# A change to a kernel

A Trainium2 kernel in Tile. Each change is traced through the code before it is run; then its result is given, and at the end why.

## The inputs

From the reference program:

~~~python
D_MODEL = 1024
BATCH = 1
SEQ = 1024
DEPTH = 1
MEM_TOKENS = 256
N_MEM_HEADS = 4
DH_MEM = 128
MEM_WIDTH = N_MEM_HEADS * DH_MEM
N_DIFF_HEADS = 8
DH_DIFF = 64
DIFF_Q_WIDTH = N_DIFF_HEADS * 2 * DH_DIFF
DIFF_V_WIDTH = N_DIFF_HEADS * 2 * DH_DIFF
Q_BLOCK = 128
POOL_WINDOWS = (2, 4, 8, 16)
POOL_GROUPS = len(POOL_WINDOWS)
POOL_GROUP_WIDTH = 128
POOL_WIDTH = POOL_GROUPS * POOL_GROUP_WIDTH
N_BRANCHES = 3
IN_COLS = 2 * DIFF_Q_WIDTH + DIFF_V_WIDTH + POOL_WIDTH + MEM_WIDTH + N_BRANCHES * D_MODEL
D_FF = 2816
CONV_WIDTH = 3
NORM_EPS = 1e-6
kernel_name = "hybrid_diffattn_pool_memxattn_convffn"
_drawn_inputs = setup_inputs
def setup_inputs(seed: int = 0) -> dict:
    key = jax.random.key(seed)
    ks = jax.random.split(key, 24)
    def nrm(k, shape, scale):
        return jax.random.normal(k, shape, jnp.float32) * scale
    def gain(k, n):
        return 1.0 + nrm(k, (DEPTH, n), 0.05)
    return {
        "x": nrm(ks[0], (BATCH, SEQ, D_MODEL), 1.0),
        "mem": nrm(ks[1], (BATCH, MEM_TOKENS, D_MODEL), 1.0),
        "norm_mix_pre": gain(ks[2], D_MODEL),
        "w_in": nrm(ks[3], (DEPTH, D_MODEL, IN_COLS), D_MODEL ** -0.5),
        "lambda_q1": nrm(ks[4], (DEPTH, DH_DIFF), 0.1),
        "lambda_k1": nrm(ks[5], (DEPTH, DH_DIFF), 0.1),
        "lambda_q2": nrm(ks[6], (DEPTH, DH_DIFF), 0.1),
        "lambda_k2": nrm(ks[7], (DEPTH, DH_DIFF), 0.1),
        "subln_g": gain(ks[8], 2 * DH_DIFF),
        "w_attn_branch": nrm(ks[9], (DEPTH, DIFF_V_WIDTH, D_MODEL), DIFF_V_WIDTH ** -0.5),
        "pool_w": nrm(ks[10], (DEPTH, POOL_GROUPS, POOL_GROUP_WIDTH, POOL_GROUP_WIDTH), POOL_GROUP_WIDTH ** -0.5),
        "pool_scale": gain(ks[11], POOL_WIDTH),
        "w_pool_branch": nrm(ks[12], (DEPTH, POOL_WIDTH, D_MODEL), POOL_WIDTH ** -0.5),
        "norm_mem": gain(ks[13], D_MODEL),
        "w_mem_kv": nrm(ks[14], (DEPTH, D_MODEL, 2 * MEM_WIDTH), D_MODEL ** -0.5),
        "w_mem_branch": nrm(ks[15], (DEPTH, MEM_WIDTH, D_MODEL), MEM_WIDTH ** -0.5),
        "w_out": nrm(ks[16], (DEPTH, D_MODEL, D_MODEL), D_MODEL ** -0.5),
        "norm_mix_post": gain(ks[17], D_MODEL),
        "norm_ffn_pre": gain(ks[18], D_MODEL),
        "w_up": nrm(ks[19], (DEPTH, D_MODEL, 2 * D_FF), D_MODEL ** -0.5),
        "conv_w": nrm(ks[20], (DEPTH, CONV_WIDTH, 2 * D_FF), CONV_WIDTH ** -0.5),
        "conv_b": nrm(ks[21], (DEPTH, 2 * D_FF), 0.02),
        "w_down": nrm(ks[22], (DEPTH, D_FF, D_MODEL), D_FF ** -0.5),
        "norm_ffn_post": gain(ks[23], D_MODEL),
    }
def setup_inputs(seed=0):
    import zlib
    import numpy as np
    out = dict(_drawn_inputs(seed))
    spreads = {}
    factors = {'lambda_k1': 17.188,
     'lambda_q2': 20.771,
     'norm_mem': 8.0,
     'conv_b': 3.316,
     'subln_g': 8.0,
     'pool_scale': 8.0}
    for name, (base, spread) in spreads.items():
        noise = np.random.default_rng([zlib.crc32(name.encode()), seed]).standard_normal(out[name].shape)
        drawn = base * np.exp(spread * noise) if base else spread * noise
        out[name] = __import__('jax').numpy.asarray(drawn.astype(out[name].dtype))
    for name, factor in factors.items():
        out[name] = (out[name] * factor).astype(out[name].dtype)
    return out
~~~

## The kernel

This version passes the check below. Parts that the changes do not touch are left out, as marked.

~~~python
from contextlib import ExitStack, nullcontext
import concourse.bass as bass
import concourse.tile as tile
from concourse import mybir
from concourse.masks import make_identity
from concourse._compat import with_exitstack
F32 = mybir.dt.float32
F32R = mybir.dt.float32r
I32 = mybir.dt.int32
AF = mybir.ActivationFunctionType
ALU = mybir.AluOpType
AX = mybir.AxisListType
P = 128
D = 1024
S = 1024
KT = D // P
H4 = KT // 2
H = 512
NM = 256
NH = 8
# ... lines 21 to 23 left out
CH = CT // 2
# ... lines 25 to 33 left out
C_G = 4096
# ... lines 35 to 43 left out
):
# ... lines 45 to 48 left out
    w_attn_branch = w_attn_branch[0]
# ... lines 50 to 58 left out
    const = ctx.enter_context(tc.tile_pool(name="const", bufs=1, side="left"))
    pad = ctx.enter_context(tc.tile_pool(name="pad", bufs=1, side="right"))
    nc.gpsimd.memset(pad.tile([P, PAD], F32, name="pad"), 0.0)
    small = ctx.enter_context(tc.tile_pool(name="small", bufs=6, side="left"))
    dram = ctx.enter_context(tc.tile_pool(name="dram", bufs=1, space=bass.MemoryType.DRAM))
    wst = ctx.enter_context(tc.tile_pool(name="wst", bufs=2, side="left"))
# ... lines 65 to 67 left out
    def bank(shape=(P, H), name="b1"):
        return ps1.tile(list(shape), F32, tag="b1", name=name)
    def pbank(shape=(P, H), name="pj"):
        return ps0.tile(list(shape), F32, tag="pj", name=name)
    def bank2(shape=(P, 2 * H), name="b2"):
        return ps2.tile(list(shape), F32, tag="b2", name=name)
    def split(hi, lo, src, scale=None):
# ... lines 75 to 85 left out
    def mm3(o, ah, al, bh, bl, first, last, onto=False):
        nc.tensor.matmul(o, ah, bh, start=first, stop=False, skip_group_check=onto)
        nc.tensor.matmul(o, ah, bl, start=False, stop=False, skip_group_check=onto)
        return nc.tensor.matmul(o, al, bh, start=False, stop=last, skip_group_check=onto)
# ... lines 90 to 104 left out
    def rstd_batch(srcs, junks, n=D):
        m = len(srcs)
        st = small.tile([P, 5, m], F32, tag="sb%d" % m, name="sb", bufs={1: 4, 2: 2, 4: 1}[m])
        for j, (src, junk) in enumerate(zip(srcs, junks)):
            nc.scalar.activation(out=junk, in_=src, func=AF.Square, accum_out=st[:, 0, j:j + 1])
        return rstd_rest(st, n)
    def rstd_rest(st, n=D):
# ... lines 112 to 117 left out
    def rstd_of(src, junk, n=D):
# ... lines 119 to 130 left out
    def transpose_split(xn, dst_h, dst_l, col):
        for g4 in range(2):
            pt = bank((P, 4, P), "pt")
            for j in range(4):
                k = 4 * g4 + j
                last = nc.tensor.transpose(pt[:, j, :], xn[:, k * P:(k + 1) * P], ident)
# ... lines 137 to 141 left out
        w = wst.tile([P, 2, H4, P], F32R, tag=("wh", "wl")[pages[0] % 2], name="wpage")
# ... lines 143 to 159 left out
        after = marks.pop("ahead", None)
# ... lines 161 to 186 left out
    marks = {}
    def six(raws, ss, op, gv, p2, between):
        a11, _, _, a22 = weight_sums(raws, ss)
# ... lines 190 to 217 left out
    ident = const.tile([P, P], F32, name="ident")
# ... lines 219 to 264 left out
    sum_d = dram.tile([NH, S], F32, name="sum_d")
    r_d = dram.tile([NH, S], F32, name="r_d")
# ... lines 267 to 275 left out
    def wsplit(src, shape, raw=None):
        if isinstance(raw, tuple):
            return raw
        raw = wload(src, shape) if raw is None else raw
        hi = wst.tile(shape, F32R, tag="wh", name="wh")
        lo = wst.tile(shape, F32R, tag="wl", name="wl")
        return hi, lo, split(hi, lo, raw)
    def chunk(w, c0, n=P):
        return w[:, c0:c0 + n].rearrange("(k p) c -> p k c", p=P)
# ... lines 285 to 288 left out
    with tc.tile_pool(name="kvm", reuse_waits="tile", bufs=1, side="right") as kvp:
# ... lines 290 to 293 left out
        with tc.tile_pool(name="pa", reuse_waits="tile", bufs=2, side="right") as pa, \
                tc.tile_pool(name="rawm", bufs=1, side="left") as rawp:
# ... lines 296 to 334 left out
            gm = pa.tile([P, 64], F32, name="gm", bufs=1)
            dve = nc.vector.tensor_copy(out=gm[:, 0:KT], in_=pg)
            order = {"act": table, "dve": dve}
# ... lines 338 to 340 left out
            def square(src, acc):
# ... lines 342 to 344 left out
            for i in range(2):
                both = bank2((P, KT, P), "pt2") if i else None
                for g4 in range(2):
                    pt = both[:, 4 * g4:4 * g4 + 4] if i else bank((P, 4, P), "pt")
# ... lines 349 to 354 left out
            def gained(i, g4, act):
                ks, ts, pt = slice(4 * g4, 4 * g4 + 4), slice(i * P, (i + 1) * P), turned[i, g4]
# ... lines 357 to 364 left out
            st = small.tile([P, 5, 2], F32, tag="sb2", name="sb", bufs=2)
# ... lines 366 to 395 left out
            def norms(names):
                st = sts["now"]
                v, y, root, t = [st[:, j, :] for j in (1, 2, 3, 4)]
                on("act", lambda: nc.scalar.activation(
                    out=root, in_=st[:, 0, :], func=AF.Sqrt, scale=1.0 / D, bias=epsilon))
                on("dve", lambda: nc.vector.tensor_scalar(
                    out=v, in0=st[:, 0, :], scalar1=-0.5 / D, scalar2=-0.5 * EPS, op0=ALU.mult, op1=ALU.add))
                on("dve", lambda: nc.vector.reciprocal(out=y, in_=root))
                if len(names) == 1:
                    on("dve", lambda: nc.vector.scalar_tensor_tensor(
                        out=t, in0=y, scalar=v, in1=y, op0=ALU.mult, op1=ALU.mult))
                else:
                    on("dve", lambda: nc.vector.tensor_tensor(out=t, in0=y, in1=y, op=ALU.mult))
                    on("dve", lambda: nc.vector.tensor_tensor(out=t, in0=t, in1=v, op=ALU.mult))
                on("dve", lambda: nc.vector.scalar_tensor_tensor(
                    out=y, in0=t, scalar=1.5, in1=y, op0=ALU.add, op1=ALU.mult))
                for j, n in enumerate(names):
                    rts[n] = y[:, j:j + 1]
# ... lines 414 to 463 left out
                hi = wst.tile([P, KT, P], F32R, tag="wh", name="wh")
                lo = wst.tile([P, KT, P], F32R, tag="wl", name="wl")
# ... lines 466 to 544 left out
        opool = ostack.enter_context(tc.tile_pool(name="omT", reuse_waits="tile", bufs=1, side="left"))
# ... lines 546 to 548 left out
        with tc.tile_pool(name="xa", reuse_waits="tile", bufs=2, side="right") as xa:
# ... lines 550 to 568 left out
            def pool_in(g, i):
                if i == 0:
                    us[g] = wsplit(chunk(w_in, C_U + g * P), [P, KT, P], ahead.pop("u", None))[:2]
                wh, wl = us[g]
# ... lines 573 to 577 left out
            es, pts = {}, {}
            def softmax(j, i, t2):
                _, qh, ql = qs[j]
                if t2 == 0:
                    es[j, i] = xa.tile([P, 4, NM], F32, name="e")
# ... lines 583 to 600 left out
            def turn(j, i):
# ... lines 602 to 604 left out
                for k in range(2):
                    pt = bank((P, 4, P), "ptx")
# ... lines 607 to 620 left out
            for j in range(MH):
                stages = []
# ... lines 623 to 630 left out
                fillers = [lambda i=i: pool_in(j, i) for i in range(2)]
                if j + 1 < MH:
                    fillers += [lambda i=i: query(j + 1, i) for i in range(2)]
                for n, k in enumerate(range(3 * j, min(3 * j + 3, CH))):
                    fillers.insert(2 * n + 1, lambda k=k: down_combinations(k))
                weave(stages, fillers)
            turn(*lag)
            weigh(*lag)
    gstack = ExitStack()
    gq = gstack.enter_context(tc.tile_pool(name="gq", reuse_waits="tile", bufs=2, side="right"))
    rstack = ExitStack()
    grp = rstack.enter_context(tc.tile_pool(name="grp", reuse_waits="tile", bufs=1, side="right"))
    ypool = bstack.enter_context(tc.tile_pool(name="ypT", reuse_waits="tile", bufs=1, side="right"))
    yph = [ypool.tile([P, S], F32R, name="yph%d" % j) for j in range(4)]
    ypl = [ypool.tile([P, S], F32R, name="ypl%d" % j) for j in range(4)]
    gt = bstack.enter_context(tc.tile_pool(name="gt", reuse_waits="tile", bufs=2, side="right"))
    def branch(b, dt):
        wb, yh, yl = ((w_mem_branch, omh, oml), (w_pool_branch, yph, ypl))[b]
        bh, bl, _ = wsplit(wb[:, dt * P:(dt + 1) * P].rearrange("(k p) c -> p k c", p=P), [P, 4, P])
        y = gt.tile([P, S], F32, name="y")
        for i in range(2):
            hs = slice(i * H, (i + 1) * H)
            pb = pbank(name="pb")
            for k in range(4):
                mm3(pb, bh[:, k, :], bl[:, k, :], yh[k][:, hs], yl[k][:, hs], k == 0, k == 3)
            nc.scalar.activation(out=y[:, hs], in_=pb, func=AF.Copy)
        nc.sync.dma_start(out=branch_d[b][dt], in_=y)
    with tc.tile_pool(name="plp", reuse_waits="tile", bufs=2, side="right") as plp:
# ... lines 659 to 666 left out
        def pool_group(g):
            w = 2 << g
            u = gq.tile([P, S], F32, tag="t", name="u")
            nc.sync.dma_start(out=u, in_=u_d[g])
            cur = u
            step = 1
            while step < w:
                nxt = plp.tile([P, S], F32, tag="sh", name="sh")
                nc.vector.tensor_copy(out=nxt[:, 0:step], in_=cur[:, 0:step])
                nc.vector.tensor_tensor(
                    out=nxt[:, step:], in0=cur[:, step:], in1=cur[:, 0:S - step], op=ALU.add)
                cur = nxt
                step *= 2
            head = small.tile([P, 16], F32, tag="head", name="head", bufs=2)
            nc.vector.tensor_tensor(out=head[:, 0:w], in0=cur[:, 0:w], in1=inv[:, 0:w], op=ALU.mult)
            nc.vector.scalar_tensor_tensor(
                out=cur[:, w:], in0=cur[:, w:], scalar=1.0 / w, in1=u[:, w:],
                op0=ALU.mult, op1=ALU.subtract)
            nc.vector.tensor_tensor(out=cur[:, 0:w], in0=head[:, 0:w], in1=u[:, 0:w], op=ALU.subtract)
            ph = plp.tile([P, S], F32R, name="ph")
            pl = plp.tile([P, S], F32R, name="pl")
            split(ph, pl, cur)
            for i in range(2):
                hs = slice(i * H, (i + 1) * H)
                py = bank(name="py")
                mm3(py, pwh[:, g, :], pwl[:, g, :], ph[:, hs], pl[:, hs], True, True)
                split(yph[g][:, hs], ypl[g][:, hs], py, scale=cols[:, 0, 44 + g:45 + g])
# ... lines 694 to 699 left out
    ostack.close()
    tstack = ExitStack()
    hcp = tstack.enter_context(tc.tile_pool(name="hc", reuse_waits="tile", bufs=1, side="left"))
    hops = {n: hcp.tile([P, 2, H4, H], F32R, name="h" + n) for n in ("T1", "T2", "T3", "T4")}
    def hop(n, k):
        if n in hops:
            return hops[n][:, 0, k, :], hops[n][:, 1, k, :]
        i, k = int(n[2]) - 1, k + H4 * (int(n[1]) - 1)
        return hTh[i][:, k, :], hTl[i][:, k, :]
    def stream_combinations(k):
        f2 = [gq.tile([P, 2, H], F32, tag="t", name="f") for _ in range(2)]
# ... lines 711 to 715 left out
        for n, o, x0, x1 in (("T1", b12, b12, b11), ("T2", b22, b22, b12), ("T3", b11, b22, b11),
                             ("T4", b21, b21, b22)):
            nc.vector.tensor_tensor(out=o, in0=x0, in1=x1, op=ALU.subtract)
# ... lines 719 to 723 left out
    bstack.close()
    with tc.tile_pool(name="gp", reuse_waits="tile", bufs=2, side="right") as gp_:
        for dt in range(0, KT, 2):
            mix = None
            for b in (1, 0):
                raws = []
                for e in range(2):
                    w = (grp if e else wst).tile([P, KT, P], F32, tag="raw", name="rawg", bufs=2 - e)
                    nc.sync.dma_start(out=w, in_=chunk(w_in, C_G + (2 - b) * D + (dt + e) * P))
                    raws.append(w)
                y = gp_.tile([P, 2, S], F32, tag="y", name="y")
                nc.sync.dma_start(out=y, in_=branch_d[b][dt:dt + 2].rearrange("e p s -> p e s"))
                g = gp_.tile([P, 2, S], F32, tag="g", name="g", bufs=3)
                s12, s43 = [gq.tile([P, 2, H4, P], F32, tag="t", name="s") for _ in range(2)]
# ... lines 738 to 745 left out
        warm = small.tile([P, 1], F32, tag="sm", name="warm")
        with tc.issue_after(sigmoid.ins):
# ... lines 748 to 757 left out
        vd = [bank2(name="vd") for _ in range(2)]
        va = [vd[t // 2][:, t % 2 * H:(t % 2 + 1) * H] for t in range(4)]
        vb = [pbank(name="ve") for _ in range(2)] + [bank(name="ve") for _ in range(2)]
# ... lines 761 to 763 left out
        def value_product(name, ws, acc, fresh, behind=None):
            for k in range(4):
                page = wst.tile([P, 2, H], F32R, tag=("wh", "wl")[pages[0] % 2], name="vpage")
                pages[0] += 1
                hi, lo = split2(page[:, 0], page[:, 1], ws[k])
                if k == 0 and behind:
                    with tc.issue_after(hi.ins), tc.issue_after(lo.ins):
                        behind()
                bh, bl = hop(name, k)
                for t in TS:
                    ts = slice(t * P, (t + 1) * P)
                    mm3(acc[t], bh[:, ts], bl[:, ts], page[:, 0], page[:, 1], fresh and k == 0, k == 3,
                        onto=not fresh)
        def key_weights(h):
            raw = wst.tile([P, KT, P], F32, tag="raw", name="rawk", bufs=2)
            with tc.issue_after(loads["v"].ins):
                nc.sync.dma_start(out=raw, in_=chunk(w_in, C_K + h * P))
            for e in range(2):
                page = wst.tile([P, 2, H4, P], F32R, tag=("wh", "wl")[pages[0] % 2], name="kpage")
                pages[0] += 1
                ks = slice(e * H4, (e + 1) * H4)
                split(page[:, 0], page[:, 1], raw[:, ks])
                nc.sync.dma_start(out=wk_d[h, :, :, ks], in_=page.bitcast(F32))
# ... lines 787 to 791 left out
        def value_out(t, f, src):
            nout[0] += 1
            if nout[0] in (9, 11):
                tag = "yg"[nout[0] // 11]
                vouts.append(gp_.tile([P, 2, 2, H], F32R, tag=tag, name="vout", bufs=3 if tag == "g" else 2))
            hl = (vouts[(nout[0] - 9) // 2][:, nout[0] % 2] if 9 <= nout[0] < 13 else
                  gq.tile([P, 2, H], F32R, tag="t", name="vhl") if nout[0] > 8 or nout[0] % 3 else
                  grp.tile([P, 2, H], F32R, tag="raw", name="vhl"))
            split(hl[:, 0], hl[:, 1], src)
# ... lines 801 to 805 left out
        for t in TS:
            nc.scalar.activation(out=vtmp[:, t], in_=va[t], func=AF.Copy)
# ... lines 808 to 810 left out
        value_combination(A11, A21, A11, ALU.subtract)
# ... lines 812 to 821 left out
        for t in TS:
            nc.scalar.activation(out=vtmp[:, t], in_=va[t], func=AF.Copy)
        value_combination(A12, A12, A11, ALU.subtract)
        value_combination(A11, A22, A11, ALU.subtract)
        vt2 = vblock(*A21)
        for t in TS:
            nc.scalar.activation(out=vt2[t], in_=vb[t], func=AF.Copy)
# ... lines 829 to 843 left out
        def channels(c0, ss=None, g=None, late=None):
            raws = []
            for e in range(2):
                w = (grp if e else wst).tile([P, KT, P], F32, tag="raw", name="rawq", bufs=2 - e)
                nc.sync.dma_start(out=w, in_=chunk(w_in, c0 + e * P))
                raws.append(w)
            g = g or gp_.tile([P, 2, S], F32, tag="g", name="gq", bufs=3)
            if ss is None:
                s12, s43 = [gq.tile([P, 2, H4, P], F32, tag="t", name="s") for _ in range(2)]
                ss = (s12[:, 0], s12[:, 1], s43[:, 0], s43[:, 1])
            seven(raws, ss, hop, g, late)
            return g
        def split_heads(g, dst, scale=None):
            for e in range(2):
                hl = gp_.tile([P, 2, S], F32R, tag="y", name="hl")
                split(hl[:, 0], hl[:, 1], g[:, e], scale=scale)
                nc.sync.dma_start(out=dst[e], in_=hl.bitcast(F32))
        ss = gp_.tile([P, 4, H4, P], F32, tag="y", name="ss")
        split_heads(channels(C_K, ss=[ss[:, j] for j in range(4)]), k_d)
        marks["ahead"] = marks["c22"]
        for h in range(0, NH, 2):
            split_heads(channels(h * P), q_d[h:h + 2], -0.125)
        for dt in (2, 4):
            g = channels(C_G + dt * P)
            nc.sync.dma_start(out=gate_d[dt:dt + 2].rearrange("e p s -> p e s"), in_=g)
        ss = gp_.tile([P, 4, H4, P], F32, tag="g", name="ss", bufs=3)
        g01 = [gq.tile([P, S], F32, tag="t", name="g01") for _ in range(2)]
        late = []
        channels(C_G, ss=[ss[:, j] for j in range(4)], g=g01, late=late)
        ready = {6: wsplit(chunk(w_in, C_G + 6 * P), [P, KT, P])}
        with tc.issue_after(ready[6][2].ins):
# ... lines 875 to 884 stand in the diff
    nc.gpsimd.affine_select(out=bias, in_=bias, compare_op=ALU.is_ge, fill=-NEG, base=896,
                            pattern=[[-1, 1152]], channel_multiplier=1)
    def head_bias(h):
        biases[h] = ap_.tile([P, 1152], F32, tag="hbias", name="hbias", bufs=2)
        nc.scalar.activation(out=biases[h], in_=bias, func=AF.Copy, scale=2.0 ** -(h + 1))
    ones = ap_.tile([P, P], F32R, name="ones", bufs=1)
    nc.gpsimd.memset(ones.bitcast(F32), 1.0)
    vtiles, last = {}, {}
    def values(h):
        v = vpool.tile([P, 2, KT, P], F32R, tag="v", name="v")
        vtiles[h] = v[:, 0], v[:, 1]
        for e in range(2):
            with tc.issue_after(last["load"].ins):
                nc.sync.dma_start(out=v[:, e].bitcast(F32), in_=v_d[h, :, e])
            yield
    qts, kts = {}, {}
    def queries(h, i):
        qts[h, i] = q = qkp.tile([P, 2, 2, H], F32R, tag="q", name="q", bufs=2)
        for c in range(2):
            for r in range(2):
                last["load"] = nc.sync.dma_start(out=q[r * 64:r * 64 + 64, :, c, :].bitcast(F32),
                                                 in_=q_d[h, c * 64:c * 64 + 64, :, i * H:(i + 1) * H])
    def key_tiles(h):
        return [qkp.tile([P, S], F32R, tag="ks%d%d" % (c, h % 2), name="ks%d" % c) for c in range(2)]
    def load_keys(h):
        for c in range(2):
            for e in range(2):
                r = 64 * (c ^ e)
                last["load"] = nc.sync.dma_start(out=kts[h][c][r:r + 64, :].bitcast(F32),
                                                 in_=k_d[h, c * 64:c * 64 + 64, e])
    def head_keys(h):
        wh, wl = [wst.tile([P, KT, P], F32R, tag=t, name=t) for t in ("wh", "wl")]
        with tc.issue_after(last["keys"].ins):
            for e, w in enumerate((wh, wl)):
                nc.sync.dma_start(out=w.bitcast(F32), in_=wk_d[h, :, e])
        ks = key_tiles(h)
        for i in range(2):
            hs = slice(i * H, (i + 1) * H)
            pq = pbank(name="pqk")
            for k in range(KT):
                if k == H4:
                    yield
                mm3(pq, wh[:, k, :], wl[:, k, :], hTh[i][:, k, :], hTl[i][:, k, :], k == 0, k == KT - 1)
            tmp = gq.tile([P, 2, H], F32R, tag="t", name="ktmp")
            split(tmp[:, 0, :], tmp[:, 1, :], pq)
            for c in range(2):
                for e in range(2):
                    r = 64 * (c ^ e)
                    nc.sync.dma_start(out=ks[c][r:r + 64, hs].bitcast(F32),
                                      in_=tmp[c * 64:c * 64 + 64, e, :].bitcast(F32))
            if i == 1:
                kts[h] = ks
            yield
    def gate(dt):
        with tc.issue_after(last["load"].ins):
            wh, wl, _ = ready.pop(dt) if dt in ready else wsplit(chunk(w_in, C_G + dt * P), [P, KT, P])
        for i in range(2):
            pg = pbank(name="pg0")
            for k in range(KT):
                if k in (2, 4, 6):
                    yield
                with tc.issue_after(last["scores"].ins) if "scores" in last else nullcontext():
                    last["gate"] = mm3(pg, wh[:, k, :], wl[:, k, :], hTh[i][:, k, :], hTl[i][:, k, :],
                                       k == 0, k == KT - 1)
            g = gq.tile([P, H], F32, tag="t", name="g0")
            nc.scalar.activation(out=g, in_=pg, func=AF.Copy)
            nc.gpsimd.dma_start(out=gate_d[dt][:, i * H:(i + 1) * H], in_=g)
            yield
    zts, ats, pns, exps, ends = {}, {}, {}, {}, {}
    biases = {}
    sums = ap_.tile([P, NH, KT], F32, name="sums", bufs=1)
    def scores(h, b, u):
        ks = kts[h]
# ... lines 958 to 962 left out
        ts = slice((t % 4) * P, (t % 4 + 1) * P)
        mx = small.tile([P, 2], F32, tag="mx", name="mx")
        sm = small.tile([P, 1], F32, tag="sm", name="sm")
# ... lines 966 to 968 left out
        for c in range(2):
            pss = bank2(name="pss2")
            for i in range(parts):
                keys = ks[c][:, i * m:(i + 1) * m]
                for j in range(2):
                    last["scores"] = nc.tensor.matmul(pss[:, i * H:i * H + m], q[:, j, c, ts], keys,
                                                      start=(j == 0), stop=(j == 1))
            z = ap_.tile([P, S], F32, tag="z%d" % c, name="z", bufs=3 - c)
# ... lines 977 to 981 left out
            z2.append(z)
            nc.scalar.activation(out=z[:, 0:n], in_=z[:, 0:n], func=AF.Exp, scale=-1.0,
                                 bias=mx[:, c:c + 1], accum_out=sm if c else sums[:, h, t:t + 1])
        exps[h, b, u] = z2, mx, sm
        if b == 3 and u == 1:
            kts.pop(h)
    def combine(h, b, u):
        z2, mx, sm = exps.pop((h, b, u))
# ... lines 990 to 992 left out
        nc.vector.scalar_tensor_tensor(
            out=mx[:, 0:1], in0=mx[:, 1:2], scalar=sums[:, h, t:t + 1], in1=nlam, op0=ALU.mult, op1=ALU.mult)
        last["combine"] = nc.vector.scalar_tensor_tensor(
# ... lines 996 to 998 left out
    def turn_weights(h, b):
        zs = [zts.pop((h, b, u)) for u in range(2)]
        ats[h, b] = []
        for k2 in range(b + 1):
            at = [ap_.tile([P, 4 * P], F32R, tag="aT", name="aT%d" % j, bufs=9) for j in range(2)]
            pt = bank((P, 4 * P), "pta")
            todo = [(kk, u) for kk in range(2) for u in range(2) if (k2, kk, u) != (b, 1, 0)]
            for j, (kk, u) in enumerate(todo):
                k = 2 * k2 + kk
                nc.tensor.transpose(pt[:, j * P:(j + 1) * P], zs[u][:, k * P:(k + 1) * P], ident)
            n = len(todo) * P
            split(at[0][:, 0:n], at[1][:, 0:n], pt[:, 0:n])
            ats[h, b].append(at)
    def weigh_values(h, b):
        at = ats.pop((h, b))
        vh, vl = vtiles[h]
        bs = slice(b * 2 * P, (b + 1) * 2 * P)
        po = bank((P, 2 * P), "poa")
        parts = [(k, slice(0, 2 * P), at[k // 2], slice((k % 2) * 2 * P, (k % 2 + 1) * 2 * P))
                 for k in range(2 * b + 1)]
        terms = [(part, i, j) for part in parts for i, j in ((0, 0), (0, 1), (1, 0))]
        last = (2 * b + 1, slice(P, 2 * P), at[b], slice(2 * P, 3 * P))
        terms[1:1] = [(last, i, j) for i, j in ((0, 0), (0, 1), (1, 0))]
        for n, ((k, qs, w, ws), i, j) in enumerate(terms):
            ends["poa"] = nc.tensor.matmul(po[:, qs], (vh, vl)[i][:, k, :], w[j][:, ws], start=(n == 0), stop=(n == len(terms) - 1))
        ao = ap_.tile([P, 2 * P], F32, tag="ao", name="ao", bufs=2)
        nc.scalar.activation(out=ao, in_=po, func=AF.Copy)
        sq = ap_.tile([P, 2 * P], F32, tag="sq", name="sq", bufs=1)
# ... lines 1027 to 1033 stand in the diff
            vtiles.pop(h)
    def head_norm(h, b):
        sqs = pns.pop((h, b))
        pn = bank((P, 2 * P), "pn")
        for j in range(2):
            nc.tensor.matmul(pn, ones, sqs[j], start=(j == 0), stop=(j == 1))
        srow = ap_.tile([1, 2 * P], F32, tag="srow", name="srow", bufs=2)
# ... lines 1041 to 1058 stand in the diff
        nc.vector.reciprocal(out=st[:, 3, :], in_=st[:, 3, :])
        for _ in range(2):
            nc.vector.tensor_tensor(out=st[:, 0, :], in0=st[:, 0, :], in1=st[:, 3, :], op=ALU.mult)
        nc.vector.tensor_scalar(out=st[:, 0, :], in0=st[:, 0, :], scalar1=64.0 / P, scalar2=64.0 * EPS,
# ... lines 1063 to 1069 stand in the diff
    kts[1] = key_tiles(1)
    queries(0, 0)
    kts[0] = key_tiles(0)
    load_keys(0)
    first = gate(6)
    head_bias(0)
    for _ in range(2):
        next(first)
    for _ in values(0):
        pass
    queries(0, 1)
    load_keys(1)
    last["keys"] = last["load"]
    with tc.issue_after(last["load"].ins):
        for dt in range(2):
            nc.sync.dma_start(out=gate_d[dt], in_=g01[dt])
    blocks = [(h, b) for h in range(NH) for b in range(4)]
    for h in range(NH):
        stages = []
        for b in range(4):
            n = 4 * h + b
            if n == 0:
                def first_scores():
                    with tc.issue_after(last["gate"].ins):
                        scores(0, 0, 0)
                stages.append(first_scores)
            else:
                stages.append(lambda h=h, b=b: scores(h, b, 0))
            if b == 1 and h + 1 < NH:
                stages.append(lambda h=h: head_bias(h + 1))
            if n >= 1:
                def weights(n=n):
                    combine(*blocks[n - 1], 1)
                    turn_weights(*blocks[n - 1])
                stages.append(weights)
            stages.append(lambda h=h, b=b: scores(h, b, 1))
            stages.append(lambda h=h, b=b: combine(h, b, 0))
            if n >= 2:
# ... lines 1108 to 1122 stand in the diff
        if h + 1 < NH:
            if h:
                fillers += steps(head_keys(h + 1), 4)
            for n, step in enumerate(steps(values(h + 1), 2)):
                fillers.insert(2 * n + 1, step)
        if h == 0:
            for n, step in enumerate(steps(first, 6)):
# ... lines 1130 to 1136 stand in the diff
    mws, pys = {}, {}
    def merge_weights(d, g):
        src = w_attn_branch[g * H:(g + 1) * H, d * 2 * P:(d + 1) * 2 * P]
        with tc.issue_after(marks["head"].ins if "head" in marks else last["combine"].ins):
# ... lines 1141 to 1167 stand in the diff
                                op0=ALU.mult)
        heads = {}
        def load_head(h):
            a = sub.tile([P, S], F32, tag="a", name="a")
            nc.sync.dma_start(out=a, in_=ao_d[h])
            rb = sub.tile([P, S], F32, tag="rb", name="rb")
            marks["head"] = nc.sync.dma_start(out=rb, in_=r_d[h:h + 1, :].partition_broadcast(P))
            heads[h] = a, rb
        def normed_head(h):
            a, rb = heads.pop(h)
            nc.vector.scalar_tensor_tensor(out=a, in0=a, scalar=gs, in1=rb, op0=ALU.mult, op1=ALU.mult)
# ... lines 1179 to 1200 stand in the diff
    mixh = [mpool.tile([P, KT, H], F32R, tag="big", name="mixh%d" % i) for i in range(2)]
    mixl = [mpool.tile([P, KT, H], F32R, tag="big", name="mixl%d" % i) for i in range(2)]
    wostack = ExitStack()
    woa = wostack.enter_context(tc.tile_pool(name="woa", reuse_waits="tile", bufs=1, side="left"))
    woh, wol = [], []
    def load_wo(pool, k):
        raw = wst.tile([P, D], F32, tag={6: "wh", 7: "wl"}.get(k, "raw"), name="rawo", bufs=2)
        nc.sync.dma_start(out=raw, in_=w_out[k * P:(k + 1) * P, :])
        woh.append(pool.tile([P, D], F32R, name="woh%d" % k))
# ... lines 1210 to 1218 stand in the diff
                nc.sync.dma_start(out=mp, in_=mixp_d[dt][:, hs])
            nc.scalar.activation(out=g, in_=g, func=AF.Sigmoid)
# ... lines 1221 to 1237 stand in the diff
    ops = {}
    def operand(pool, name):
        ops[name] = pool.tile([P, 2, H4, H], F32R, tag="big", name=name)
    def split_op(name, src, ks=slice(None), cs=slice(None)):
        split(ops[name][:, 0, ks, cs], ops[name][:, 1, ks, cs], src)
    yp = mstack.enter_context(tc.tile_pool(name="yp", reuse_waits="tile", bufs=1, side="right"))
    go = yp.tile([P, D], F32, tag="gain", name="go", bufs=2)
    nc.sync.dma_start(out=go, in_=norm_mix_post[0:1, :].partition_broadcast(P))
    gf = yp.tile([P, D], F32, tag="gain", name="gf", bufs=2)
    nc.sync.dma_start(out=gf, in_=norm_ffn_pre[0:1, :].partition_broadcast(P))
    def turn_rows(y2, t):
        i, cs = t // 4, slice((t % 4) * P, (t % 4 + 1) * P)
        for g4 in range(2):
            pt = bank((P, 4, P), "pt")
            for j in range(4):
                k = 4 * g4 + j
                nc.tensor.transpose(pt[:, j, :], y2[:, k * P:(k + 1) * P], ident)
            nc.scalar.activation(out=F[i][:, 4 * g4:4 * g4 + 4, cs], in_=pt, func=AF.Copy)
    def early_operands(c):
        cs = slice(c * P, (c + 1) * P)
        split_op("B21", F[0][:, H4:KT, cs], cs=cs)
        split_op("B11", F[0][:, 0:H4, cs], cs=cs)
    def late_blocks(c, n):
        cs = slice(c * P, (c + n) * P)
        return cs, [F[i][:, k * H4:(k + 1) * H4, cs] for i in range(2) for k in range(2)]
    def late_difference(c, n):
        _, (b11, _, b12, _) = late_blocks(c, n)
        nc.vector.tensor_tensor(out=b12, in0=b12, in1=b11, op=ALU.subtract)
    def late_operands(c, n):
# ... lines 1267 to 1269 left out
        nc.vector.tensor_tensor(out=b22, in0=b22, in1=b12, op=ALU.subtract)
        split_op("T2", b22, cs=cs)
        nc.vector.tensor_tensor(out=b11, in0=b22, in1=b11, op=ALU.subtract)
        split_op("T3", b11, cs=cs)
        nc.vector.tensor_tensor(out=b21, in0=b21, in1=b22, op=ALU.subtract)
        split_op("T4", b21, cs=cs)
    with tc.tile_pool(name="wo", reuse_waits="tile", bufs=1, side="right") as wo:
# ... lines 1277 to 1279 left out
        for t in range(KT):
# ... lines 1281 to 1285 left out
            po = bank2(name="pout")
            for k in range(KT):
                for j in range(2):
                    hs = slice(j * H, (j + 1) * H)
                    mm3(po[:, hs], mixh[i][:, k, c:c + P], mixl[i][:, k, c:c + P],
                        woh[k][:, hs], wol[k][:, hs], k == 0, k == KT - 1)
# ... lines 1292 to 1310 left out
    wostack.close()
    tpool = mstack.enter_context(tc.tile_pool(name="tp", reuse_waits="tile", bufs=3, side="left"))
    fp = mstack.enter_context(tc.tile_pool(name="ff", reuse_waits="tile", bufs=2, side="right"))
    def eop(n, k):
        return ops[n][:, 0, k, :], ops[n][:, 1, k, :]
    def raw_up(ct, part):
# ... lines 1317 to 1320 left out
        nc.sync.dma_start(out=w, in_=chunk(w_up, (part * CT + ct) * P))
        return w
    def early_products(c0):
        w = wst.tile([P, H4, 2 * P], F32, tag="raw", name="rawe", bufs=2)
        nc.sync.dma_start(out=w, in_=w_up[D // 2:D, c0 * P:(c0 + 2) * P].rearrange("(k p) c -> p k c", p=P))
        p2 = fp.tile([P, 2, H], F32, tag="gv", name="p2")
        for e in range(2):
            pc = (bank2(name="pc")[:, 0:H] if e else pbank(name="pa"))
            product(w[:, :, e * P:(e + 1) * P], eop, "B21", pc)
            nc.scalar.activation(out=p2[:, e, :], in_=pc, func=AF.Copy)
# ... lines 1331 to 1343 left out
    def mix_channels(ct, gv, cvt):
        for part in range(2):
# ... lines 1346 to 1349 left out
            for sh in (1, 2):
                w = cols[:, 2 - sh, cc:cc + 1]
                nc.vector.scalar_tensor_tensor(
                    out=cv[:, sh:], in0=u[:, 0:S - sh], scalar=w, in1=cv[:, sh:], op0=ALU.mult, op1=ALU.add)
# ... lines 1354 to 1359 left out
    for ct in range(CT):
        raws = [raw_up(ct, part) for part in range(2)]
        s12, s43 = [yp.tile([P, 2, H4, P], F32, tag="gain", name="s", bufs=2) for _ in range(2)]
        gv = fp.tile([P, 2, S], F32, tag="gv", name="gv")
        p2 = back[:, ct % 8]
        nc.sync.dma_start(out=p2, in_=p2_d[ct])
        last = six(raws, (s12[:, 0], s12[:, 1], s43[:, 0], s43[:, 1]), eop, gv, p2, rest)
        if ct % 2 == 0:
            cvt = fpool.tile([P, 4, S], F32, tag="f", name="cvt")
        def rest(last=last, ct=ct, gv=gv, cvt=cvt):
            last()
# ... lines 1371 to 1383 left out
    page.append(page_tiles(tpool))
    q1, q2 = [blocks4(tpool, "big") for _ in range(2)]
    f1, f2 = [blocks4(fpool, "f") for _ in range(2)]
    g2 = [fp.tile([P, 2, 2, H], F32, tag="gv", name="row2") for _ in range(2)]
    rows = [g2[t // 2][:, t % 2] for t in range(4)]
    rows += [yp.tile([P, 2, H], F32, tag="y", name="row", bufs=3) for t in range(3)]
    rows.append(yp.tile([P, 2, H], F32, tag="gain", name="row", bufs=2))
# ... lines 1391 to 1393 left out
    def load_ff(half, tok, i):
        k, n = pairs[i]
        src = ff_d[half * CH + k:half * CH + k + n, :, tok * H:(tok + 1) * H]
        nc.sync.dma_start(out=blk[half][tok][i][:, 0:n], in_=src.rearrange("e p t -> p e t"))
    def prepare(name, i):
        k, n = pairs[i]
        a11, a21, a12, a22 = [blk[half][tok][i][:, 0:n] for half in range(2) for tok in range(2)]
        b = wst.tile([P, 2, H], F32, tag=("raw", "wh")[nraw[0] % 4 // 2], name="br", bufs=2)[:, 0:n]
        nraw[0] += 1
        if name in ("B11", "B21", "B22"):
            half, part = int(name[1]) - 1, int(name[2]) - 1
            src = w_down[(half * CH + k) * P:(half * CH + k + n) * P, part * H:(part + 1) * H]
            nc.sync.dma_start(out=b, in_=src.rearrange("(e p) c -> p e c", p=P))
# ... lines 1407 to 1417 left out
        for n2, o, x0, x1, op in (("T2", a21, a21, a22, ALU.add), ("T2", a11, a21, a11, ALU.subtract),
                                  ("B22", a12, a12, a11, ALU.subtract), ("B22", a11, a22, a11, ALU.subtract)):
# ... lines 1420 to 1422 left out
        first = marks["c22"] if (name, i) == ("B11", 2) else marks["row"] if name == "T4" and i else None
        with tc.issue_after(first.ins) if first else nullcontext():
            for p, src in ((pb, b), (pa, a)):
                split(p[:, 0, 0:n], p[:, 1, 0:n], src)
        return [(pa[:, 0, e], pa[:, 1, e], pb[:, 0, e], pb[:, 1, e]) for e in range(n)]
    pd = [bank2(name="pd") for _ in range(2)]
    pa = [pd[t // 2][:, t % 2 * H:(t % 2 + 1) * H] for t in range(4)]
    pb = [pbank(name="pe") for _ in range(2)] + [bank(name="pe") for _ in range(2)]
    def passes(acc, t, fs, first, last, fresh):
        ah, al, bh, bl = fs
        ts = slice(t * P, (t + 1) * P)
        mm3(acc[t], ah[:, ts], al[:, ts], bh, bl, fresh and first, last, onto=not fresh)
    def product_d(name, acc, fresh, fillers=(), order=(0, 2, 1, 3)):
        for i in range(NP):
            fs = prepare(name, i)
            for e, f in enumerate(fs):
                for t in order:
                    passes(acc, t, f, i == 0 and e == 0, i == NP - 1 and e == len(fs) - 1, fresh)
            if i < len(fillers):
                fillers[i]()
    def evict(acc, t, o, x=None):
        if x is None:
            marks["row"] = nc.scalar.activation(out=o, in_=acc[t], func=AF.Copy)
# ... lines 1446 to 1466 left out
    def norms():
        junk = q1[1].rearrange("p a b -> p (a b)")
        rs.extend(rstd_batch([rows[t].rearrange("p a b -> p (a b)") for t in range(4)], [junk] * 4))
    def load_x1(row):
        x1 = wst.tile([P, D], F32, tag="wl", name="x1", bufs=2)
        nc.sync.dma_start(out=x1, in_=x1_d[row])
# ... lines 1473 to 1483 left out
    def start_row(t):
        st = small.tile([P, 10], F32, tag="st", name="st")
# ... lines 1486 to 1503 left out
    for t in (0, 2, 1, 3):
# ... lines 1505 to 1507 left out
        st = sts[t]
# ... lines 1509 to 1517 left out
        for j in range(2):
            hs = slice(j * H, (j + 1) * H)
# ... lines 1520 to 1527 left out
def kernel(**inputs):
# ... lines 1529 to 1535 left out
    for name in _INS:
        a = _np.ascontiguousarray(inputs[name])
        arrays[f"in_{name}_dram"] = a
        args.append(nc.dram_tensor(f"in_{name}_dram", a.shape, _mybir.dt.from_np(a.dtype), kind="ExternalInput").ap())
    for i, (shape, dtype) in enumerate(_OUTS):
        dt = _mybir.dt.from_np(_np.dtype(dtype))
        args.append(nc.dram_tensor(f"out_{i}_dram", shape, dt, kind="ExternalOutput").ap())
# ... lines 1543 to 1547 left out
~~~

## The check

Each version is built for the chip and then run in the instruction-level simulator with its race detector on. The run must end, and the outputs must be finite and agree with the reference within bounds. A version can fail by a data race, a semaphore race, a deadlock, NaN or inf, wrong values, a read of memory that it has not written, or a refusal by the build. The simulator fills memory that was never written with NaN and refuses most reads of bytes that still belong to an earlier tile. Tile gives a tile its slot at its first write; tiles of one tag take their slots in the order in which the code first writes them, while other ready work may be reordered; a deadlock over slots is found when the kernel is built.

## Change 1, to the kernel above

~~~diff
--- before.py
+++ after.py
@@ -875,10 +875,11 @@
             late[0]()
     rstack.close()
     tstack.close()
+    kstack = ExitStack()
+    qkp = kstack.enter_context(tc.tile_pool(name="qkp", reuse_waits="tile", bufs=1, side="right"))
     cstack = ExitStack()
     vpool = cstack.enter_context(tc.tile_pool(name="vp", reuse_waits="tile", bufs=2, side="right"))
     ap_ = cstack.enter_context(tc.tile_pool(name="att", reuse_waits="tile", bufs=3, side="right"))
-    qkp = cstack.enter_context(tc.tile_pool(name="qkp", reuse_waits="tile", bufs=1, side="right"))
     bias = ap_.tile([P, 1152], F32, name="bias", bufs=1)
     nc.gpsimd.iota(bias, pattern=[[-1, 1152]], base=896, channel_multiplier=1,
                    allow_small_or_imprecise_dtypes=True)
@@ -1027,7 +1028,8 @@
         nc.scalar.activation(out=sq, in_=po, func=AF.Square)
         sqs = [ap_.tile([P, 2 * P], F32R, tag="sq%d" % j, name="sq%d" % j, bufs=1) for j in range(2)]
         nc.scalar.activation(out=sqs[0], in_=sq, func=AF.Copy)
-        ends["square"] = nc.gpsimd.tensor_tensor(out=sqs[1], in0=sq, in1=sqs[0].bitcast(F32), op=ALU.subtract)
+        engine = nc.vector if h == NH - 1 and b >= 2 else nc.gpsimd
+        ends["square"] = engine.tensor_tensor(out=sqs[1], in0=sq, in1=sqs[0].bitcast(F32), op=ALU.subtract)
         nc.gpsimd.dma_start(out=ao_d[h][:, bs], in_=ao)
         pns[h, b] = sqs
         if b == 3:
@@ -1041,18 +1043,22 @@
         nc.scalar.activation(out=srow, in_=pn[0:1, :], func=AF.Copy)
         nc.gpsimd.dma_start(out=ss_d[h:h + 1, b * 2 * P:(b + 1) * 2 * P], in_=srow)
     HG = NH // 2
+    GROUPS = (slice(0, HG), slice(HG, NH - 1), slice(NH - 1, NH))
     hns = {}
     def turn_sums(g):
+        hs = GROUPS[g]
+        n = (hs.stop - hs.start) * KT
         pt = bank((P, P), "ptn")
-        nc.tensor.transpose(pt[0:HG * KT, :], sums[:, g * HG:(g + 1) * HG].rearrange("p h t -> p (h t)"), ident)
+        nc.tensor.transpose(pt[0:n, :], sums[:, hs].rearrange("p h t -> p (h t)"), ident)
         row = ap_.tile([HG * KT, P], F32, tag="trow", name="trow", bufs=1)
-        nc.scalar.activation(out=row, in_=pt[0:HG * KT, :], func=AF.Copy)
-        nc.scalar.dma_start(out=sum_d[g * HG:(g + 1) * HG].rearrange("h (t p) -> (h t) p", p=P), in_=row)
+        nc.scalar.activation(out=row[0:n], in_=pt[0:n, :], func=AF.Copy)
+        nc.scalar.dma_start(out=sum_d[hs].rearrange("h (t p) -> (h t) p", p=P), in_=row[0:n])
     def load_norms(g):
-        st = small.tile([P, 4, HG, 8], F32, tag="hn", name="hn", bufs=1)
+        hs = GROUPS[g]
+        st = small.tile([P, 4, HG, 8], F32, tag="hn", name="hn", bufs=1)[:, :, 0:hs.stop - hs.start]
         for src, r in ((ss_d, 0), (sum_d, 3)):
-            with tc.issue_after(marks["head"].ins) if g else nullcontext():
-                nc.sync.dma_start(out=st[:, r], in_=src[g * HG:(g + 1) * HG].rearrange("h (p f) -> p h f", f=8))
+            with tc.issue_after(marks["head"].ins) if g == 2 else nullcontext():
+                nc.sync.dma_start(out=st[:, r], in_=src[hs].rearrange("h (p f) -> p h f", f=8))
         hns[g] = st
     def head_norms(g):
         st = hns.pop(g).rearrange("p r h f -> p r (h f)")
@@ -1063,7 +1069,7 @@
                                 op0=ALU.mult, op1=ALU.add)
         newton(st[:, 1, :], st[:, 0, :], st[:, 2, :])
         nc.vector.tensor_tensor(out=st[:, 1, :], in0=st[:, 1, :], in1=st[:, 3, :], op=ALU.mult)
-        nc.sync.dma_start(out=r_d[g * HG:(g + 1) * HG].rearrange("h (p f) -> p h f", f=8),
+        nc.sync.dma_start(out=r_d[GROUPS[g]].rearrange("h (p f) -> p h f", f=8),
                           in_=st[:, 1, :].rearrange("p (h f) -> p h f", f=8))
     def steps(gen, n):
         return [lambda: next(gen, None)] * n
@@ -1108,15 +1114,17 @@
                 stages.append(lambda n=n: head_norm(*blocks[n - 2]))
             if n >= 1:
                 stages.append(lambda n=n: weigh_values(*blocks[n - 1]))
-            if h == HG and b == 0:
-                stages.append(lambda: turn_sums(0))
-            if h == HG and b == 1:
-                stages.append(lambda: load_norms(0))
-            if h == HG and b == 3:
-                def norms():
-                    with tc.issue_after(last["combine"].ins):
-                        head_norms(0)
-                stages.append(norms)
+            if h in (HG, NH - 1):
+                g = h // (NH - 1)
+                if b == 0:
+                    stages.append(lambda g=g: turn_sums(g))
+                if b == 1:
+                    stages.append(lambda g=g: load_norms(g))
+                if b == 3 - g:
+                    def norms(g=g):
+                        with tc.issue_after(last["combine"].ins):
+                            head_norms(g)
+                    stages.append(norms)
             if b in (1, 3) and h + 1 < NH:
                 stages.append(lambda h=h, b=b: queries(h + 1, b // 2))
         fillers = []
@@ -1130,7 +1138,7 @@
                 fillers.insert(min(2 * n, len(fillers)), step)
         if h == NH - 1:
             tail = steps(gate(7), 8)
-            fillers, tail = fillers + tail[:4], tail[4:]
+            fillers, tail = fillers + tail[:6], tail[6:]
         weave(stages, fillers)
     combine(*blocks[-1], 1)
     turn_weights(*blocks[-1])
@@ -1141,27 +1149,45 @@
             raw = wload(src.rearrange("(k p) c -> p k c", p=P), [P, H4, 2 * P])
             mws[d, g] = wsplit(None, [P, H4, 2 * P], raw)[:2]
     merge_weights(0, 0)
-    turn_sums(1)
+    for step in tail:
+        step()
+    turn_sums(2)
     head_norm(*blocks[-2])
     weigh_values(*blocks[-1])
     head_norm(*blocks[-1])
     cstack.close()
     dstack = ExitStack()
     atp = dstack.enter_context(tc.tile_pool(name="atp", reuse_waits="tile", bufs=1, side="right"))
-    ath = [atp.tile([P, S], F32R, name="ath%d" % h) for h in range(NH)]
-    atl = [atp.tile([P, S], F32R, name="atl%d" % h) for h in range(NH)]
-    def merge_heads(d, g):
-        if g == 0:
-            both = ([bank2((P, 2, H), "pya") for _ in range(2)] if d % 2 == 0 else
+    at = [qkp.tile([P, 2, S], F32R, tag="q", name="at%d" % h, bufs=2) if h in (2, 3) else
+          [qkp.tile([P, S], F32R, tag="ks%d%d" % (c, h), name="at%d%d" % (c, h)) for c in range(2)] if h < 2 else
+          atp.tile([P, 2, S], F32R, name="at%d" % h) for h in range(NH)]
+    ath, atl = [[a[c] if h < 2 else a[:, c] for h, a in enumerate(at)] for c in range(2)]
+    def merge_heads(d, ks):
+        if 0 in ks:
+            both = ([bank2((P, 2, H), "pya") for _ in range(2)] if d == 0 else
                     [(bank(name="pya"), pbank(name="pya")) for _ in range(2)])
-            pys[d] = [[b[:, 0, :], b[:, 1, :]] if d % 2 == 0 else list(b) for b in both]
-        wh, wl = mws.pop((d, g))
-        order = [(k, e, i) for k in range(H4) for e in range(2) for i in range(2)]
-        if d >= 2 and g == 1:
-            order = [(k, e, i) for e in range(2) for i in range(2) for k in range(H4)]
-        for k, e, i in order:
-            h, hs, es = g * HG + k, slice(i * H, (i + 1) * H), slice(e * P, (e + 1) * P)
-            mm3(pys[d][e][i], wh[:, k, es], wl[:, k, es], ath[h][:, hs], atl[h][:, hs], h == 0, h == NH - 1)
+            for e, b in enumerate(both):
+                pys[2 * d + e] = [b[:, 0, :], b[:, 1, :]] if d == 0 else list(b)
+        for h in ks:
+            wh, wl = mws[d, h // HG]
+            k = h % HG
+            for e in range(2):
+                es = slice(e * P, (e + 1) * P)
+                for i in range(2):
+                    hs = slice(i * H, (i + 1) * H)
+                    mm3(pys[2 * d + e][i], wh[:, k, es], wl[:, k, es], ath[h][:, hs], atl[h][:, hs],
+                        h == 0, h == NH - 1)
+    def merge_one(dt):
+        wh, wl = wsplit(chunk(w_attn_branch, dt * P), [P, KT, P])[:2]
+        if dt < 6:
+            b = bank2((P, 2, H), "pya")
+            pys[dt] = [b[:, 0, :], b[:, 1, :]]
+        else:
+            pys[dt] = [bank(name="pya"), pbank(name="pya")]
+        for i in range(2):
+            hs = slice(i * H, (i + 1) * H)
+            for k in range(KT):
+                mm3(pys[dt][i], wh[:, k, :], wl[:, k, :], ath[k][:, hs], atl[k][:, hs], k == 0, k == KT - 1)
     with tc.tile_pool(name="sub", reuse_waits="tile", bufs=4, side="right") as sub:
         gs = sub.tile([P, 1], F32, name="gs", bufs=1)
         nc.vector.tensor_scalar(out=gs, in0=cols[:, 1, 44:45], scalar1=1.0 - LAM_INIT, scalar2=None,
@@ -1179,22 +1205,22 @@
             split(ath[h], atl[h], a)
         for h in range(HG):
             load_head(h)
-        load_norms(1)
-        for n, step in enumerate(tail):
-            with tc.issue_after(ends["poa"].ins) if n else nullcontext():
-                step()
-        for h in range(HG):
-            normed_head(h)
+        load_norms(2)
+        normed_head(0)
+        normed_head(1)
+        merge_heads(0, range(HG))
         merge_weights(1, 0)
+        normed_head(2)
+        normed_head(3)
+        merge_heads(1, range(HG))
+        merge_weights(0, 1)
         with tc.issue_after(ends["square"].ins):
-            head_norms(1)
-        merge_heads(0, 0)
-        merge_weights(0, 1)
-        merge_heads(1, 0)
-        merge_weights(1, 1)
+            head_norms(2)
         for h in range(HG, NH):
             load_head(h)
             normed_head(h)
+        merge_heads(0, range(HG, NH))
+        merge_weights(1, 1)
     hstack.close()
     mstack = ExitStack()
     mpool = mstack.enter_context(tc.tile_pool(name="mh", reuse_waits="tile", bufs=4, side="left"))
@@ -1210,9 +1236,10 @@
         wol.append(pool.tile([P, D], F32R, name="wol%d" % k))
         split(woh[k], wol[k], raw)
     def merge(dt):
-        for i, py in enumerate(pys[dt // 2][dt % 2]):
+        for i, py in enumerate(pys.pop(dt)):
             hs = slice(i * H, (i + 1) * H)
-            gm2 = gq.tile([P, 2, H], F32, tag="t", name="gm2")
+            gm2 = (gq.tile([P, 2, H], F32, tag="t", name="gm2") if i else
+                   gmp.tile([P, 2, H], F32, tag="gm", name="gm2"))
             g, mp = gm2[:, 0, :], gm2[:, 1, :]
             with tc.issue_after(marks["head"].ins):
                 nc.sync.dma_start(out=g, in_=gate_d[dt][:, hs])
@@ -1221,17 +1248,19 @@
             nc.vector.tensor_tensor(out=g, in0=py, in1=g, op=ALU.mult)
             nc.vector.tensor_tensor(out=g, in0=g, in1=mp, op=ALU.add)
             split(mixh[i][:, dt, :], mixl[i][:, dt, :], g)
-    for d in range(4):
-        if d >= 2:
-            for g in range(2):
-                merge_weights(d, g)
-            merge_heads(d, 0)
-        merge_heads(d, 1)
-        for e in range(2):
-            merge(2 * d + e)
+    gmp = dstack.enter_context(tc.tile_pool(name="gm", reuse_waits="tile", bufs=3, side="right"))
+    for dt in range(2):
+        merge(dt)
+    merge_heads(1, range(HG, NH))
+    for dt in range(2, 4):
+        merge(dt)
+    for dt in range(4, KT):
+        merge_one(dt)
+        merge(dt)
     for k in range(4):
         load_wo(woa, k)
     dstack.close()
+    kstack.close()
     gstack.close()
     fpool = mstack.enter_context(tc.tile_pool(name="f2", reuse_waits="tile", bufs=2, side="right"))
     F = [None, None]
~~~

### Trace

1. The hunks, in the diff's order.
- Hunk 1: `qkp` moves into a new `kstack`, opened on the right side before `vpool` and `ap_`, so it outlives `cstack.close()`.
- Hunk 2: the subtraction into `sqs[1]` runs on VectorE for h = 7, b >= 2; operands `sq`, `sqs[0]`.
- Hunk 3: `GROUPS` splits the heads as 0:4, 4:7, 7:8. `turn_sums` uses n = 32, 24, 8 rows of `pt` (tag "b1") and `row`. `load_norms` slices the "hn" tile (bufs=1).
- Hunk 4: `head_norms` writes `r_d[GROUPS[g]]`.
- Hunk 5: the norm stages also run at h = 7 for g = 1 (b = 0, 1, 2).
- Hunk 6: six steps of `gate(7)` become fillers, two remain in `tail`.
- Hunk 7: `tail` runs early; `turn_sums(2)`; `ath`/`atl` for heads 0 to 3 reuse `qkp` tags "ks00", "ks10", "ks01", "ks11" and "q"; `merge_heads` takes a head range; `merge_one` is new.
- Hunk 8: `normed_head`, `merge_heads`, `merge_weights` and `head_norms(2)` are reordered inside `sub`.
- Hunk 9: `merge` reads `pys.pop(dt)`; `gm2` for i = 0 comes from `gmp`.
- Hunk 10: pool `gm` (bufs=3), the new merge loop, `kstack.close()`.

2. Pool nesting (hunks 1, 10). The right side opens `gq`, `qkp`, `vpool`, `ap_`, then closes `cstack`. It opens `atp` and `sub`, closes `sub`, opens `gm`, then closes `dstack`, `kstack`, `gstack`. Every close is of the latest open pool. Space after `cstack.close()`: `qkp` holds 4 × 4 KiB + 2 × 8 KiB = 32 KiB, while `atp` falls from 16 × 4 = 64 KiB to 4 × 8 = 32 KiB. `gm` adds 3 × 4 = 12 KiB only after `sub` has released at least 32 KiB. The peak does not grow.

3. Hunk 2. VectorE reads two SBUF tiles that both start at partition 0, so they share a quadrant, and it writes SBUF. Its neighbours on VectorE touch other tiles, and Tile draws the edge from the ScalarE copy into `sqs[0]`. The operands are legal.

4. Hunk 5, g = 1 at h = 7. Are the rows written in time? `turn_sums(1)` at b = 0 reads `sums[:, 4:7]`, finished by `scores(6, 3, 1)` in the previous head. `load_norms(1)` at b = 1 (n = 29) comes after the stage `head_norm(*blocks[27])`, which is (6, 3), the last writer of `ss_d[6]`. For h = 4, `g = 4 // 7 = 0` and the stages fall at b = 0, 1, 3 as before. The "hn" slot is freed by `head_norms(0)` at h = 4 and by `head_norms(1)` at h = 7, b = 2, each before the next load. Both reads are covered.

5. Hunks 3 and 4, the sliced tile. For g = 1, `st` has shape [P, 4, 3, 8]. The merge `(h f)` joins step 8 × 3 with step 1 × 8 into 24 contiguous elements, all loaded for r = 0 and r = 3. For g = 2 it is 8 elements. The transposes write 24 and 8 partitions from partition 0, and `row[0:n]` copies only those. No unwritten column enters.

6. Hunk 6. `gate` yields at k = 2, 4, 6 and at the end of each i, so eight steps in all. After step 6 the `pg` of i = 1 is open with k = 0 to 3 done. `for step in tail:` completes it after `merge_weights(0, 0)`. The "wh"/"wl" tags (bufs=2) then hold the gate pair and the (0, 0) pair, which fits.

7. Hunk 7, tag reuse. A "q" tile [P, 2, 2, 512] is 8 KiB, equal to [P, 2, 1024]. The "ks" tiles keep shape [P, S]. Earlier holders are released after the last `scores`. The tag names match: `"ks%d%d" % (c, h)` with h < 2 equals `(c, h % 2)`.

8. Hunk 8, who writes `ath[h]` before its first read? The only writer is `split(ath[h], atl[h], a)` in `normed_head(h)`. The new order is:
`normed_head(0)`, `normed_head(1)`, `merge_heads(0, range(HG))`, `merge_weights(1, 0)`, `normed_head(2)`, `normed_head(3)`.
`HG = NH // 2 = 4`, so `for h in ks:` runs h = 0, 1, 2, 3.
- h = 0: `mm3(pys[0][0], wh[:, 0, 0:128], ..., ath[0][:, 0:512], atl[0][:, 0:512], True, False)` reads tiles that are already split.
- h = 1: the same, with written tiles.
- h = 2: `mm3` reads `ath[2][:, 0:512]`, which is `at2[:, 0, 0:512]`. No instruction traced so far has written `at2`.
- h = 3: likewise `at3`.

Does any line close this? `load_head` writes only `a` and `rb` in `sub`. The earlier "q" tiles are other tiles under the same tag. The old code ran `for h in range(HG): normed_head(h)` before `merge_heads(0, 0)`, and that ordering went out with the removed block. Tile derives dependencies from trace order, so the later `normed_head(2)` becomes a write after this read and cannot supply it. The matmul reads `at2` before its first write, on every schedule. A "q" slot at that point holds query data of head 7, which belongs to an earlier tile.

9. Could slots deadlock around that read? `at2` and `at3` need the two "q" slots, released once `scores(7, 3, 1)` ends. Nothing in `merge_heads` holds them back, so no cycle arises there. How the builder treats a read of a tile that has no slot yet, the Trainium skill does not say.

10. Weight slots in hunk 8. (1, 0) takes the gate's slot. (0, 1) takes the slot of (0, 0), whose readers in `merge_heads(0, range(HG))` are traced earlier. (1, 1) follows the readers of (1, 0). `merge_one(4)` follows `merge_heads(0, range(HG, NH))`, and `merge_one(5)` follows `merge_heads(1, range(HG, NH))`. Each slot is free when wanted.

11. PSUM. d = 0 holds two "b2" tiles; d = 1 holds two "b1" and two "pj" tiles, the same as the old d = 0 and d = 1. The pool sizes are in lines left out. No other `bank` is asked for while they are open. `merge_one(4)` and `merge_one(5)` take "b2" after `merge(0)` and `merge(1)`. `start` is set at h = 0 or k = 0 for each bank, and `pys[dt]` carries two halves for `merge`. The column mapping `dt = 2 * d + e` agrees with `d * 2 * P + e * P`.

12. Weighing. Steps 2 to 7, 10 and 11 close. Step 8 is certain: `merge_heads(0, range(HG))` reads `ath[2]`, `atl[2]`, `ath[3]`, `atl[3]` before `normed_head(2)` and `normed_head(3)` write them. NaN or wrong values in `pys[0]` and `pys[1]` would only follow from that read. A refusal at build is possible but rests on builder behaviour that the printed lines do not show. The forecast is a failure by a read of unwritten memory that still holds another tile's data.

Verdict before the run: it reads memory that it has not written, or goes out of bounds (chance of passing: 3 in 100).

### Result

The version read memory that it had not written, or went out of bounds.

~~~text
RuntimeError: Attempt to read data for sbuf tensor at2_8766 (id: 1239) accessed memory that's potentially conflicting with
  - q_7962 (line 903, id: 1098)
~~~

## Trying a fix

Step 8 found this fault: the refused `at2_8766` is `at[2]`, read by `merge_heads(0, range(HG))`, while `q_7962` from line 903 is the earlier tile of tag "q". The repair must put `normed_head(2)` and `normed_head(3)` first; moving the merge below them also covers `at3`.

~~~diff
--- before.py
+++ after.py
@@ -1209,8 +1209,8 @@
         normed_head(0)
         normed_head(1)
-        merge_heads(0, range(HG))
         merge_weights(1, 0)
         normed_head(2)
         normed_head(3)
+        merge_heads(0, range(HG))
         merge_heads(1, range(HG))
         merge_weights(0, 1)
~~~

All four early heads are split before either merge reads them, and heads 4 to 7 are still split before their merges. `merge_weights(1, 0)` now precedes the readers of pair (0, 0), but it takes the slots of `gate(7)`, whose last matmuls are traced in `tail`; `merge_weights(0, 1)` still follows those readers. No tile or PSUM bank is added. What remains is a second fault in code the stopped run never reached, such as the `gm` pool or `merge_one`. Chance of passing: 87 in 100.

The patched version passed the check.

The run confirms the repair in the simulator; the patched version was not run on a chip. It cures the fault: heads 2 and 3 are split before either early merge. The matmuls of heads 0 and 1 now stand later in the code but still read only their own tiles, so only the place of that merge between the two pairs of `normed_head` calls is given up. The other hunks passed together; none was tested alone.

## Why change 1 failed

The deciding rule comes from the check's description: the simulator refuses most reads of bytes that still belong to an earlier tile, this matmul's among them, and a tile gets its slot at its first write. A write traced later cannot supply the read. The kernel before the change ran `for h in range(HG): normed_head(h)` ahead of `merge_heads(0, 0)`, which protected the same matmuls.

A chip would be harmed too (not run): heads 2 and 3 would enter `pys[0]` and `pys[1]` as stale bytes instead of normed outputs.

The trace in hindsight. Step 8 decided it, naming `at2` and the "q" slot. Its "query data of head 7" fits the order of `queries`, though the message names no head.

Step 2 holds for the right side, which is what it counts. After `cstack.close()` `qkp` (32 KiB) stays beside `atp` (32 KiB), level with the old 64 KiB, and with the 32 KiB of `a` and `rb` in `sub` both versions reach about 96 KiB. `gm` adds its 12 KiB only once `sub` has closed, so that later phase grows from 64 to 76 KiB and stays below the 96. Step 2 does not weigh the left-side pools open in that phase; the build accepted the layout.

Step 9's doubt is settled: the build passed and the simulator refused the read. Step 11 rested on PSUM pool sizes left out; the patched version keeps those lines and passed.

To carry over. When a change interleaves per-head producers with a consumer that takes a range of heads, expand the range with real numbers and check that every tile it reads has its writer earlier in the code. A slot that a tile takes over from an earlier tile of the same tag holds the earlier tile's bytes until that write.
